# A change to a kernel

A Trainium2 kernel in raw Bass. Each change is traced through the code before it is run; then its result is given, and at the end why.

## The inputs

From the reference program:

~~~python
D_MODEL = 1024
BATCH = 1
SEQ = 512
DEPTH = 2
HEAD_DIM = 64
N_A_LAYERS = DEPTH // 2
N_B_LAYERS = DEPTH - N_A_LAYERS
MAIN_W = (3 * D_MODEL) // 4
DIFF_HEADS = MAIN_W // (2 * HEAD_DIM)
DIFF_W = DIFF_HEADS * 2 * HEAD_DIM
SB_HEADS = MAIN_W // HEAD_DIM
SB_W = SB_HEADS * HEAD_DIM
MEM_HEADS = 4
MEM_LEN = 256
MEM_W = D_MODEL - MAIN_W
MEM_HEAD_DIM = MEM_W // MEM_HEADS
MIX_W = DIFF_W + MEM_W
A_IN = 3 * DIFF_W + MEM_W + MIX_W
B_IN = SB_W + MEM_W + MIX_W
ROPE_DIM = HEAD_DIM // 4
ROPE_THETA = 500000.0
BLOCK = 128
EPS = 1e-6
CHUNK = 64
GM_WIDTH = 1024
GM_GROUPS = 4
GM_BLOCK = 128
MLA_HEADS = 8
MLA_NOPE = 128
MLA_ROPE = 64
MLA_VDIM = 128
MLA_QK_DIM = MLA_NOPE + MLA_ROPE
MLA_Q_RANK = 384
MLA_KV_RANK = 256
MLA_WIDTH = MLA_HEADS * MLA_VDIM
ROPE_THETA_2 = 10000.0
Q_BLOCK = 128
LRU_WIDTH = 1280
LRU_BLOCKS = 16
LRU_BW = LRU_WIDTH // LRU_BLOCKS
LRU_C = 8.0
CONV_W = 4
N_IN = sum(IN_SIZES)
_drawn_inputs = setup_inputs
def setup_inputs(seed=0):
    out = dict(first_inputs(seed))
    for name, value in second_inputs(seed + 1).items():
        if name != "x":
            out[name + "_2"] = value
    return out
def setup_inputs(seed=0):
    import zlib
    import numpy as np
    out = dict(_drawn_inputs(seed))
    spreads = {}
    factors = {'a_q_norm': 4.754,
     'a_k_norm': 4.111,
     'a_lambda_q1': 3.3,
     'a_lambda_k2': 8.0,
     'a_subln': 3.773,
     'kv_norm': 5.679,
     'b_norm': 5.498,
     'mem_norm': 8.0,
     'mem_q_norm': 8.0,
     'mem_k_norm': 8.0,
     'gm_ln_g_2': 40.288,
     'gm_ln_b_2': 42.424,
     'gm_bs_2': 36.8,
     'mla_q_norm_g_2': 23.371,
     'mla_kv_norm_g_2': 22.996,
     'lru_b_a_2': 64.0,
     'lru_b_x_2': 64.0,
     'post_norm_g_2': 23.032,
     'lru_conv_w_2': 4.9,
     'lru_conv_b_2': 8.0,
     'lru_w_a_2': 8.0,
     'lru_w_x_2': 8.0,
     'lru_lambda_2': 8.0,
     'w_proj_c_2': 4.444}
    for name, (base, spread) in spreads.items():
        noise = np.random.default_rng([zlib.crc32(name.encode()), seed]).standard_normal(out[name].shape)
        drawn = base * np.exp(spread * noise) if base else spread * noise
        out[name] = __import__('jax').numpy.asarray(drawn.astype(out[name].dtype))
    for name, factor in factors.items():
        out[name] = (out[name] * factor).astype(out[name].dtype)
    return out
~~~

## The kernel

This version passes the check below. Parts that the changes do not touch are left out, as marked.

~~~python
import math
import numpy as np
import concourse.bass as bass
from concourse import mybir
FP32 = mybir.dt.float32
FP32R = mybir.dt.float32r
INT32 = mybir.dt.int32
BF16 = mybir.dt.bfloat16
ACT = mybir.ActivationFunctionType
ALU = mybir.AluOpType
AX_X = mybir.AxisListType.X
P = 128
SEQ, DM = 512, 1024
KT = DM // P
TB = SEQ // P
HD = 64
# ... lines 17 to 21 left out
MH = 4
LAYERS = 2
LH = 8
QR, KVR = 3, 2
LW = 1280
LT = LW // P
LB = 80
# ... lines 29 to 39 stand in the diff
    out = []
    for l in range(2):
        out += names(f"mem{l}.k", 2) + names(f"mem{l}.v", 2)
    for s in ("a", "b"):
        if s == "a":
            out += names("a.q", MT) + names("a.k", MT) + names("a.v", 6)
        else:
# ... lines 47 to 49 left out
def branch_out(s, blocks):
    out, at = [], 0
    for d in range(KT):
        out.append(f"{s}.merge{d}")
        while at * 8 < blocks * (d + 1):
            out.append(f"{s}.proj{at}")
            at += 1
    return out
def layer_stream():
    out = names("cq", QR) + names("ckv", KVR) + ["kr"] + names("zb", LH) + names("uv", 2) + names("up", 7)
    out += branch_out("b", 8)
    out += names("gv", 8)
# ... lines 62 to 68 stand in the diff
SLOTS = NF + LAYERS * NL
def columns(parts):
    at, out = 0, {}
    for name, n in parts:
        out[name] = at
        at += n
    return out, at
FIRST_COLS, N_FIRST = columns([("a_norm", 8), ("kv_norm", 8), ("b_norm", 8), ("mem_norm", 16), ("a_q", 1),
                               ("a_k", 1), ("subln", 1), ("mem_q", 2), ("mem_k", 2), ("lam", 4)])
LAYER_COLS, N_LAYER = columns([("pre", 8), ("cq", QR), ("ckv", KVR), ("post", 8), ("conv", 4 * LT),
                               ("conv_b", LT), ("b_a", LT), ("b_x", LT), ("lam", LT)])
# ... lines 80 to 83 left out
class Signals:
# ... lines 85 to 88 left out
    def sem(self, kind):
        if kind not in self.sems:
            self.sems[kind] = self.nc.alloc_semaphore(f"{self.section}_{kind}")
            self.counts[kind] = 0
        return self.sems[kind]
    def mark(self, kind, *keys):
        sem = self.sem(kind)
        self.counts[kind] += 1
        for key in keys:
            self.plan[key, self.section] = (kind, self.counts[kind])
        return sem, 1
    def after(self, *key):
        if not self.rehearsed:
            return self.sem("rehearsal"), 1
        kind, count = self.rehearsed[key, self.section]
        return self.sem(kind), count
class Part:
    COUNTED = frozenset("job read sq sq_used sums sums_used std ln_var half_var_used std_used raw raw_used nrm nrm_used "
                        "turned turned_used gate gate_used score score_used max exp beta rest_of prob ptp pt unit mix "
# ... lines 108 to 112 left out
    def mark(self, kind, *keys):
        return self.signals.mark(kind, *[self.named(k) for k in keys])
    def after(self, *key):
        return self.signals.after(*self.named(key))
def build(nc, stream, x_in, mem_in, pos_in, const_in, tables_in, first_in, layer_in, rows_in, ws_in, out, plans):
    base = -(-nc.sbuf_base // 64) * 64
    cursor = [0]
    def place(name, at, shape, dt=FP32):
        size = int(np.prod(shape[1:]))
        assert base + 4 * (at + size) <= nc.sbuf_usable_end, name
        return nc.alloc_sbuf_tensor_at(name, shape, dt, offset=base + 4 * at)
    def sb(name, shape, dt=FP32):
        at = cursor[0]
        cursor[0] += -(-int(np.prod(shape[1:])) // 8) * 8
        return place(name, at, shape, dt)
# ... lines 128 to 135 left out
    lcols = sb("lcol", [P, LAYERS, N_LAYER])
    at_sq = cursor[0]
    sq = sb("sq", [P, 2, SEQ])
# ... lines 139 to 141 left out
    tmp = sb("tmp", [P, SEQ])
# ... lines 143 to 145 left out
    lam8 = sb("lam8", [P, 2, LT])
# ... lines 147 to 152 left out
    y = sb("y", [P, LT, 2, SEQ], FP32R)
    at_0 = cursor[0]
    at_1 = at_y + 2 * MT * SEQ + TB * MAIN
    km, vm = place("km", at_1, [P, 2, 2, MEM]), place("vm", at_1 + 1024, [P, 2, 2, MEM])
    qm, yf1 = place("qm", at_1 + 2048, [P, 2, SEQ]), place("yf1", at_1 + 3072, [P, KT, SEQ])
    memraw = place("memraw", at_1 + 7168, [P, KT, MEM])
    PT = 1664
    prob1, pt1 = place("prob1", at_raw, [P, 8, SEQ]), place("pt1", at_1 + 7168, [P, 2 * PT + 2 * P])
    pt3 = place("pt3", at_sq, [P, PT])
    q1, k1 = place("q1", at_y, [P, MT, SEQ]), place("k1", at_y + 3072, [P, MT, SEQ])
    v1 = place("v1", at_y + 6144, [P, TB, MAIN])
    yf2, kept = place("yf2", at_0, [P, KT, SEQ]), place("kept", at_0 + 4096, [P, SEQ])
    qr = place("qr", at_0 + 4608, [P, 4, SEQ])
    craw, prob2 = place("craw", at_0 + 6656, [P, QR + KVR, SEQ]), place("prob2", at_0 + 6656, [P, 4, SEQ])
    qn, kn = place("qn", at_h, [P, LH, SEQ]), place("kn", at_h + 4096, [P, LH, SEQ])
    pt2 = place("pt2", at_y, [P, 3 * PT])
    kr, v2 = place("kr", at_y + 5120, [P, SEQ]), place("v2", at_y + 5632, [P, TB, DM])
    merged = place("merged", at_0, [P, KT, SEQ])
    gv = place("gv", at_0 + 4608, [P, TB, DM])
    ws, bs = place("ws", at_0 + 8704, [P, 4, P]), place("bs", at_0 + 9216, [P, 4 * P])
# ... lines 173 to 178 stand in the diff
        return nc.alloc_psum_tensor(name, [P, SEQ], FP32)
    proj = [bank("proj0"), bank("proj1")]
    stat, turned = bank("stat"), bank("turned")
    score = [bank("score0"), bank("score1")]
    ptp, mix = bank("ptp"), bank("mix")
    apart = (score + proj, [ptp, turned])
    beside = (score + [turned, proj[1]], [ptp, ptp])
# ... lines 186 to 191 left out
    def lc(l, name, i=0):
        return lcols[:, l, LAYER_COLS[name] + i:LAYER_COLS[name] + i + 1]
# ... lines 194 to 199 left out
    layers_done = nc.alloc_semaphore("layers_done")
    cols_loaded = nc.alloc_semaphore("cols_loaded")
    rows_loaded = nc.alloc_semaphore("rows_loaded")
    stored = nc.alloc_semaphore("stored")
    signals = Signals(nc, "run", plans)
    first = Part(signals, "first")
    layers = [Part(signals, l) for l in range(LAYERS)]
# ... lines 207 to 212 stand in the diff
    def steps_of(kind):
        return [(t, e, i) for t, hs in enumerate(tiles_of(kind)) for i in range(TB) for e in range(len(hs))]
    def unit_of(kind, t, e):
        return t * len(tiles_of(kind)[0]) + e
    def lead(kind):
        return 3
    def run(kind, ahead, now, after):
        steps = steps_of(kind)
        for z in range(-max(d for _, d in ahead), len(steps) + max(d for _, d in after)):
# ... lines 222 to 240 left out
    def pt_cols(kind, u, kb, a, b):
        at = (SEQ if kind == "mem" else SEQ - P) * kb
        return pt_home(kind, u)[:, at + a:at + b]
    def pt_blocks(kind, u, i, nk):
        wide = SEQ if kind == "mem" else SEQ - P
        if nk == 1:
            return pt_home(kind, u)[:, i * P:i * P + P].unsqueeze(1)
        return pt_home(kind, u)[:, 0:nk * wide].rearrange("p (k q) -> p k q", k=nk)[:, :, i * P:i * P + P] \
            if i * P + P <= wide else pt_last(kind, u, nk, wide)
    def pt_last(kind, u, nk, wide):
        at = SEQ - wide
        return pt_home(kind, u)[:, at:at + nk * wide].rearrange("p (k q) -> p k q", k=nk)[:, :, wide - P:wide]
    def mix_of(kind, e):
        return stat if kind == "mla" and e else mix
# ... lines 255 to 262 left out
    class Counts:
        def __init__(self):
            self.n = dict.fromkeys(("job", "sq", "norm", "turn", "head", "step", "map", "unit", "tile", "gate"), 0)
        def next(self, what):
            self.n[what] += 1
            return self.n[what] - 1
    def sp_program(sp):
# ... lines 270 to 274 left out
        sp.dma_start(tmp[:, :].bitcast(INT32), pos_in[0:1, :].partition_broadcast(P)).then_inc(consts_loaded, 16)
# ... lines 276 to 284 left out
    def pool_program(pool):
        for p in range(SLOTS):
            pool.wait_ge(split_upper, p + 1)
            for a in range(0, SLOT, SLOT // 4):
                b = a + SLOT // 4
                ins = nc.gpsimd.tensor_tensor(lower[:, p % RING, a:b], raw_ring[:, p % RAWS, a:b],
                                              upper[:, p % RING, a:b].bitcast(FP32), ALU.subtract)
            ins.then_inc(split_lower, 1)
    def pe_program(pe):
        class Stream:
# ... lines 295 to 298 left out
            def slot(self, name):
                r = self.at[name] % RING
                return lambda a, b: (upper[:, r, a:b], lower[:, r, a:b])
            def need(self, name):
                p = self.at[name]
                if p not in self.seen:
                    assert p - self.gone < RING, name
                    self.seen.add(p)
                    pe.wait_ge(split_lower, p + 1)
            def finish(self, name):
                self.finish_at(self.at[name] + 1)
            def finish_at(self, p):
                self.done = p
        last_at = {}
        def hold(S, j, b):
            at = j % 2 if b < 2 else b
            if at in last_at:
                pe.wait_ge(*S.after("read", last_at[at]))
            last_at[at] = j
        def mm(o, lhsT, rhs, start, stop):
            return nc.tensor.matmul(o, lhsT, rhs, start=start, stop=stop)
        def products(o, lhsT, rhs, start, stop):
            first_ = nc.tensor.matmul(o, lhsT[0], rhs[0], start=start, stop=False)
            nc.tensor.matmul(o, lhsT[0], rhs[1], start=False, stop=False)
            return first_, nc.tensor.matmul(o, lhsT[1], rhs[0], start=False, stop=stop)
        def both(src, tile, a, b):
            return src[:, tile, 0, a:b], src[:, tile, 1, a:b]
        def release(W, ins):
            if W.done > W.gone:
                ins.then_inc(slots_used, W.done - W.gone)
                W.gone = W.done
        def job_units(S, C, W, pairs, cols=SEQ, at=None):
            j = C.next("job")
            at = j % 2 if at is None else at
            if at in last_at:
                pe.wait_ge(*S.after("read", last_at[at]))
            last_at[at] = j
            for n, (name, lhsT, rhs, key) in enumerate(pairs):
# ... lines 337 to 339 left out
                begun, ins = products(proj[at][:, 0:cols], lhsT, rhs, n == 0, n == len(pairs) - 1)
# ... lines 341 to 345 left out
            ins.then_inc(*S.mark("projected", ("job", j)))
        def job(S, C, W, pairs, cols=SEQ):
            for _ in job_units(S, C, W, pairs, cols):
                pass
# ... lines 350 to 355 left out
        def full(S, C, W, name, src, key, cols=SEQ, release_=True):
# ... lines 357 to 361 left out
        def tokens(S, C, W, slots, src, key, width, blocks, first_tile=0, reads=False):
            j0 = C.n["job"]
            per = SLOT // width
            for n, name in enumerate(slots):
                s = W.slot(name)
                W.need(name)
                for b in range(blocks):
# ... lines 369 to 371 left out
                    for k in range(per):
# ... lines 373 to 375 left out
                        begun, ins = products(o, both(src, tile, b * P, b * P + P), s(k * width, k * width + width),
# ... lines 377 to 379 left out
                    if n == len(slots) - 1:
                        ins.then_inc(*S.mark("projected", ("job", C.next("job"))))
                        plans["released", j0 + b] = W.gone
                    elif reads and b == blocks - 1:
                        ins.then_inc(*S.mark("tiles_read", ("tiles_read", n)))
                W.finish(name)
        def group(S, C, W, slots, src, key):
            j0 = C.n["job"]
            for k in range(KT):
                for b, name in enumerate(slots):
# ... lines 390 to 395 left out
                    begun, ins = products(token_bank(j0 + b, b)[:, :], s(k * P, k * P + P), both(src, k, 0, SEQ),
# ... lines 397 to 399 left out
                    if k == KT - 1:
                        ins.then_inc(*S.mark("projected", ("job", C.next("job"))))
                        plans["released", j0 + b] = W.gone
                        W.finish(name)
        def squares(S, C, weights, n, cols=SEQ, between=None):
# ... lines 405 to 409 left out
            for i in range(n):
# ... lines 411 to 413 left out
                pe.wait_ge(*S.after("sq", t))
                ins = mm(stat[:, 0:cols], weights, sq[:, t % 2, 0:cols], i == 0, i == n - 1)
                ins.then_inc(*S.mark("summed", ("sq_used", t), ("sums", m)))
        def turn(S, C, swap, n):
# ... lines 418 to 421 left out
            mm(turned[:, :], swap, nrm[:, n % 2, :], True, True).then_inc(*S.mark("turned", ("turned", m)))
        def heads(S, C, W, jobs, rotate, cols=SEQ, together=None):
# ... lines 424 to 448 left out
        def attention(S, C, kind, score_ops, value, after=(), gates=None):
# ... lines 450 to 452 left out
            for j in (1, 2):
                pe.wait_ge(*S.after("read", C.n["job"] - j))
            if C.n["turn"]:
                pe.wait_ge(*S.after("turned_used", C.n["turn"] - 1))
            def scores(z, t, e, i):
                if e:
                    return
                n, opened = keys(kind, i), []
# ... lines 461 to 466 left out
                for y_ in range(len(opened[0][1])):
                    for b, ops, mask in opened:
                        ins = mm(scores4[b % 4][:, 0:n], *ops[y_], y_ == 0, y_ == len(ops) - 1 and mask is None)
                        if mask is None:
                            ins.then_inc(*S.mark("scored", ("score", b)))
# ... lines 472 to 475 left out
            def now(z, t, e, i):
# ... lines 477 to 482 left out
                for kb in range(keys(kind, i) // P):
                    ins = nc.tensor.transpose(ptps[s % 2][:, kb * P:kb * P + P], src[:, kb * P:kb * P + P],
                                              c("ident"))
                ins.then_inc(*S.mark("transposed", ("ptp", s)))
# ... lines 487 to 493 left out
            late = []
            def mixing():
# ... lines 496 to 502 left out
                for kb in range(nk):
                    q0 = 0 if kind == "mem" else kb * P
                    for e in heads_:
                        u = u0 + unit_of(kind, t, e)
                        o = mix_of(kind, e)[0 if kind == "mla" else HD * e:P if width == P else HD * e + HD, q0:SEQ]
                        ins = mm(o, value(t, e, kb), pt_cols(kind, u, kb, q0, SEQ), kb == 0, kb == nk - 1)
                ins.then_inc(*S.mark("mixed", *[("unit", u0 + unit_of(kind, t, e)) for e in heads_], ("mix", tile)))
# ... lines 510 to 517 left out
        S, C = first, Counts()
        W = Stream()
# ... lines 520 to 572 left out
        for l in range(LAYERS):
# ... lines 574 to 587 left out
            def up(n0, n, first_in_):
                pairs = []
# ... lines 590 to 607 left out
            W.finish("up6")
# ... lines 609 to 611 left out
            def mla_ops(t, e, i, m, n):
                hd, lo = 2 * t + e, HD * e
                return [(qn[:, hd, i * P:i * P + P], kn[:, hd, 0:n]),
                        (qr[lo:lo + HD, t, i * P:i * P + P], kr[lo:lo + HD, 0:n])], mask_of("chunk")
            pe.wait_ge(*S.after("sums_used", C.n["norm"] - 1))
            attention(S, C, "mla", mla_ops, lambda t, e, kb: v2[:, kb, (2 * t + e) * P:(2 * t + e) * P + P])
            pe.wait_ge(*S.after("mix_used", C.n["tile"] - 1))
            def out_and_merge(s, blocks):
                for d in range(KT):
                    full(S, C, W, f"{s}.merge{d}", h, (lambda k: ("h2", k)) if s == "b" and d == 0 else None, release_=False)
                    pairs = []
                    for k in range(blocks):
                        n = blocks * d + k
                        w = W.slot(f"{s}.proj{n // 8}")
                        pairs.append((f"{s}.proj{n // 8}", w(n % 8 * P, n % 8 * P + P), both(y, k, 0, SEQ),
                                      ("y", s, k) if d == 0 else None))
                    job(S, C, W, pairs)
                    after = [f"{s}.proj{blocks * (d + 1) // 8}", f"{s}.merge{d + 1}"] if d < KT - 1 else []
                    W.finish_at(min([W.at[n] for n in after] or [W.at[f"{s}.proj{blocks - 1}"] + 1]))
# ... lines 631 to 633 left out
            def mixed_tokens(d):
# ... lines 635 to 638 left out
                for half in range(2):
                    row = bs_halves[0:1, half, d // 2 * P:d // 2 * P + P]
                    mm(score[d % 2][:, :].rearrange("p (n q) -> p n q", n=TB), one_row[0:1, :],
                       row.unsqueeze(1).broadcast_to((1, TB, P)), half == 0, False)
                for n in range(TB):
                    if d == 0:
                        pe.wait_ge(*S.after("gv", n))
                    ins = mm(score[d % 2][:, n * P:n * P + P], gv[:, n, d * P:d * P + P], ws[:, d // 2, :], False, n == TB - 1)
                ins.then_inc(*S.mark("scored", ("mixed_tokens", d)))
            for d in range(KT):
                full(S, C, W, f"u{d}", h, None)
                full(S, C, W, f"za{d}", h, None)
                if d:
                    mixed_tokens(d - 1)
            mixed_tokens(KT - 1)
# ... lines 654 to 676 stand in the diff
                squares(S, C, c("ones"), KT)
    def act_program(act):
        loaded = [None]
        def tables(name="natural_log_exp_and_others"):
            if loaded[0] != name:
                nc.scalar.preload_act_table_set(name)
                loaded[0] = name
# ... lines 684 to 691 left out
        def next_job(S, C):
            j = C.next("job")
            feed(plans["released", j] + RING)
            return j
        def squares(S, C, srcs, scale, cols=SEQ, jobs=False):
            if jobs:
                next_job(S, C)
            for i, (src, key) in enumerate(srcs):
                if jobs and i + 1 < len(srcs):
                    next_job(S, C)
                t = C.next("sq")
# ... lines 703 to 706 left out
                nc.scalar.activation(sq[:, t % 2, 0:cols], src, ACT.Square).then_inc(*S.mark("squared", ("sq", t)))
            root(S, C, scale, cols)
        def root(S, C, scale, cols=SEQ):
            m = C.next("norm")
            act.wait_ge(*S.after("sums", m))
            if m >= 2:
                act.wait_ge(*S.after("std_used", m - 2))
            tables()
            nc.scalar.activation(std[:, m % 2, 0:cols], stat[:, 0:cols], ACT.Ln, bias=small[:, 0:1], scale=scale)\
# ... lines 716 to 718 left out
            nc.scalar.activation(half_var[:, 0:cols], stat[:, 0:cols], ACT.Identity, bias=small[:, 1:2], scale=-0.5 * scale)\
# ... lines 720 to 723 left out
        def heads(S, C, n, cols=SEQ, together=False):
            for i in range(n + 1):
                if i < n:
                    j, k, t = next_job(S, C), C.next("head"), C.next("sq")
                    bank_ = token_bank(j, i if together and i < 4 else 0)
# ... lines 729 to 731 left out
                    nc.scalar.activation(raw[:, k % 2, 0:cols], bank_[:, 0:cols], ACT.Copy)\
# ... lines 733 to 735 left out
                    nc.scalar.activation(sq[:, t % 2, 0:cols], bank_[:, 0:cols], ACT.Square)\
                        .then_inc(*S.mark("squared", ("sq", t), ("read", j)))
                if i:
                    root(S, C, 1.0 / HD, cols)
        def take(S, C, dst, func=ACT.Copy, cols=SEQ, keys_=(), waits=(), block=0, bank_=None, used=True, **more):
            j = next_job(S, C)
            if func != ACT.Copy:
                loaded[0] = None
            act.wait_ge(*S.after("job", j))
            for key in waits:
                act.wait_ge(*S.after(*key))
            src = token_bank(j, block) if bank_ is None else bank_
            nc.scalar.activation(dst, src[:, 0:cols], func, **more)\
                .then_inc(*S.mark("taken", *([("read", j)] if used else []), *keys_))
        def take_gate(S, C, func, block=0):
            g = C.next("gate")
            take(S, C, gate[:, g % 2, :], func, keys_=[("gate", g)], block=block,
                 waits=[("gate_used", g - 2)] if g >= 2 else [])
        def attention(S, C, kind, after=((lambda t: None, 1),), gates=None):
# ... lines 755 to 759 left out
            def free(s):
                if s >= 4:
                    act.wait_ge(*S.after("ptp", s - 4))
# ... lines 763 to 770 left out
            def exps(z, t, e, i):
# ... lines 772 to 774 left out
                for m in range(maps(kind)):
                    b = b0 + z * maps(kind) + m
                    act.wait_ge(*S.after("max", b))
                    nc.scalar.activation(prob(s, m)[:, 0:n], scores4[b % 4][:, 0:n], ACT.Exp,
                                         bias=small[:, 16 + b % 4:17 + b % 4], scale=scale,
                                         accum_out=small[:, 20 + b % 4:21 + b % 4])\
                        .then_inc(*S.mark("exps", ("exp", b), ("score_used", b)))
            def now(z, t, e, i):
                s, u = C.next("step"), u0 + unit_of(kind, t, e)
                act.wait_ge(*S.after("ptp", s))
# ... lines 785 to 797 left out
            if kind in ("stick", "mem"):
                act.wait_ge(*S.after("std_used", C.n["norm"] - 1))
# ... lines 800 to 802 left out
        S, C = first, Counts()
# ... lines 804 to 809 left out
        nc.scalar.activation(small[:, 10:12], ptp[:, 0:2], ACT.Exp).then_inc(*S.mark("lam_exps", ("lam_exps",)))
# ... lines 811 to 817 left out
        for l, s in enumerate("ab"):
# ... lines 819 to 831 left out
            def mix_square(t):
                k = C.next("sq")
                act.wait_ge(*S.after("mix", t))
                if k >= 2:
                    act.wait_ge(*S.after("sq_used", k - 2))
                nc.scalar.activation(sq[:, k % 2, :], mix[:, :], ACT.Square)\
                    .then_inc(*S.mark("squared", ("sq", k)))
# ... lines 839 to 854 left out
        for l in range(LAYERS):
            S, loaded[0] = layers[l], None
            for n in range(QR + KVR):
                j, t = next_job(S, C), C.next("sq")
                bank_ = token_bank(j, n if n < 4 else 0)
                act.wait_ge(*S.after("job", j))
                nc.scalar.activation(craw[:, n, :], bank_[:, :], ACT.Copy)\
# ... lines 862 to 864 left out
                nc.scalar.activation(sq[:, t % 2, :], bank_[:, :], ACT.Square)\
                    .then_inc(*S.mark("squared", ("sq", t), ("read", j)))
# ... lines 867 to 869 left out
            def take_head():
                k = C.next("head")
                take(S, C, nrm[:, k % 2, :], keys_=[("nrm", k)], waits=[("nrm_used", k - 2)] if k >= head0 + 2 else [])
            take_head()
            for t in range(LH):
                take(S, C, yf2[:, t, :], ACT.Silu, keys_=[("silu", "b", t)])
            for g in range(2):
                for b in range(TB):
                    take(S, C, v2[:, b, g * 512:g * 512 + 512], keys_=[("values_ready",)], block=b)
            for t in range(LH // 2):
                take_head()
            for t in range(LH):
                take(S, C, qn[:, t, :])
            for t in range(LH):
                take(S, C, kn[:, t, :], keys_=[("heads_ready",)])
            attention(S, C, "mla")
            def out_and_merge():
                for d in range(KT):
                    take_gate(S, C, ACT.Sigmoid)
# ... lines 889 to 894 left out
            for g in range(2):
                for b in range(TB):
                    take(S, C, gv[:, b, g * 512:g * 512 + 512], keys_=[("gv_raw", b, g)], block=b)
            for b in range(TB):
                act.wait_ge(*S.after("gv_var", b))
                loaded[0] = None
                nc.scalar.activation(small[:, 34 + 4 * b:35 + 4 * b], small[:, 33 + 4 * b:34 + 4 * b], ACT.Sqrt,
                                     bias=small[:, 0:1]).then_inc(*S.mark("gv_root", ("gv_std", b)))
            for d in range(KT):
                take(S, C, raw[:, d % 2, :], keys_=[("u", d)], waits=[("u_used", d - 2)] if d >= 2 else [])
# ... lines 905 to 907 left out
            for t in range(LT):
                take(S, C, xpad[:, t % 2, 3:3 + SEQ], keys_=[("xraw", t)],
                     waits=[("xraw_used", t - 2)] if t >= 2 else [("u_used", KT - 1)])
            tables()
            lam = lcols[:, l, LAYER_COLS["lam"]:LAYER_COLS["lam"] + LT]
            nc.scalar.activation(lam8[:, 0, :], lam, ACT.Abs).then_inc(*S.mark("rates", ("rate0",)))
            act.wait_ge(*S.after("rate0"))
            nc.scalar.activation(lam8[:, 0, :], lam8[:, 0, :], ACT.Exp, scale=-1.0).then_inc(*S.mark("rates", ("rate1",)))
# ... lines 916 to 925 stand in the diff
                act.wait_ge(*S.after("gx", t))
                nc.scalar.activation(late[:, t, 0, :], state[:, t, :], ACT.Exp, scale=lam8[:, 1, t:t + 1])\
                    .then_inc(*S.mark("decay", ("a2", t)))
                act.wait_ge(*S.after("a2", t))
                nc.scalar.activation(state[:, t, :], state[:, t, :], ACT.Exp, scale=lam8[:, 0, t:t + 1])\
                    .then_inc(*S.mark("decay", ("a", t)))
            for t in range(LT):
                loaded[0] = None
                act.wait_ge(*S.after("rest", t))
                nc.scalar.activation(late[:, t, 0, :], late[:, t, 0, :], ACT.Sqrt)\
                    .then_inc(*S.mark("decay", ("mult", t)))
            for t in range(LT):
                take_gate(S, C, ACT.Silu, block=t if t < 4 else 0)
            out_and_merge()
            for d in range(KT):
                j, t = next_job(S, C), C.next("sq")
# ... lines 942 to 946 left out
                nc.scalar.activation(sq[:, t % 2, :], proj[j % 2][:, :], ACT.Square)\
                    .then_inc(*S.mark("squared", ("sq", t), ("read", j)))
            root(S, C, 1.0 / DM)
            if l < LAYERS - 1:
                squares(S, C, [(x[:, k, :], ("x", k)) for k in range(KT)], 1.0 / DM)
    def dve_program(dve):
        chain = [0]
        def link(S, ins, *keys_):
            chain[0] += 1
            ins.then_inc(*S.mark("vector", ("v", chain[0]), *keys_))
            dve.wait_ge(*S.after("v", chain[0]))
        step = link
        def inverse(S, C, cols=SEQ):
            m = C.next("norm")
# ... lines 961 to 969 left out
        def split(S, dst, src, *keys_):
            link(S, nc.vector.tensor_copy(dst[:, 0, :], src))
            link(S, nc.vector.tensor_tensor(dst[:, 1, :], src, dst[:, 0, :].bitcast(FP32), ALU.subtract), *keys_)
        def norm_in(S, C, dst, src, gain, tag, inv=None, cols=SEQ, keep=None, free=None):
            m, s = inv or inverse(S, C, cols)
            if keep is not None:
                link(S, nc.vector.tensor_copy(keep, s), ("std_used", m))
# ... lines 977 to 988 left out
            link(S, nc.vector.tensor_copy(kept[:, :], r), ("std_used", m))
        def rotate(S, C, n, dst, *keys_):
            m = C.next("turn")
            t = nrm[:, n % 2, :]
            dve.wait_ge(*S.after("turned", m))
# ... lines 994 to 996 left out
        def heads(S, C, dsts, gains, rotated, ready, cols=SEQ):
# ... lines 998 to 1009 left out
        def attention(S, C, kind, finish, aside=lambda z: None, gates=False):
# ... lines 1011 to 1063 left out
        def gated(S, dst, tile, *key):
            dve.wait_ge(*S.after("mix", tile))
            dve.wait_ge(*S.after("silu", *key))
            link(S, nc.vector.tensor_tensor(dst, mix[:, :], dst, ALU.mult), ("mix_used", tile))
        def gated_pair(S, t, tile):
            dve.wait_ge(*S.after("mix", tile))
# ... lines 1070 to 1073 left out
        S, C = first, Counts()
# ... lines 1075 to 1115 left out
        for l, s in enumerate("ab"):
# ... lines 1117 to 1122 left out
            else:
                inv = norm_in(S, C, h, x, lambda k: fc("kv_norm", k), ("kv",), keep=gate[:, 0, :])
                C.n["job"] += MT + 2 * TB
                last = C.n["job"] - 1
# ... lines 1127 to 1161 left out
        for l in range(LAYERS):
# ... lines 1163 to 1199 left out
            def out_and_merge(s):
                for d in range(KT):
# ... lines 1202 to 1208 left out
                    if s == "b":
                        step(S, nc.vector.tensor_tensor(merged[:, d, :], proj[j % 2][:, :], gate[:, g % 2, :], ALU.mult),
                             ("read", j), ("gate_used", g), ("merged", d))
                    else:
                        link(S, nc.vector.tensor_tensor(tmp[:, :], proj[j % 2][:, :], gate[:, g % 2, :], ALU.mult),
                             ("read", j), ("gate_used", g))
                        link(S, nc.vector.tensor_tensor(merged[:, d, :], merged[:, d, :], tmp[:, :], ALU.add),
# ... lines 1216 to 1218 left out
            link(S, nc.vector.memset(ws[HD:P, :, 0:HD], 0.0))
# ... lines 1220 to 1238 left out
            for d in range(KT):
# ... lines 1240 to 1243 left out
                link(S, nc.vector.tensor_tensor(tmp[:, :], score[d % 2][:, :], raw[:, d % 2, :], ALU.mult),
                     ("mixed_used", d), ("u_used", d))
                dve.wait_ge(*S.after("gate", g))
                link(S, nc.vector.tensor_tensor(tmp[:, :], tmp[:, :], gate[:, g % 2, :], ALU.mult), ("gate_used", g))
                split(S, y[:, d, :, :], tmp[:, :], ("y", "a", d))
            out_and_merge("a")
            link(S, nc.vector.memset(xpad[:, :, 0:3], 0.0), ("xpad_zero",))
            for t in range(LT):
                C.next("job")
                dve.wait_ge(*S.after("xraw", t))
                src, dst = xpad[:, t % 2, :], tmp[:, :]
                link(S, nc.vector.tensor_scalar(dst, src[:, 0:SEQ], lc(l, "conv", t), lc(l, "conv_b", t), ALU.mult, ALU.add))
                for k in range(1, 4):
                    link(S, nc.vector.scalar_tensor_tensor(out=dst, in0=src[:, k:k + SEQ], scalar=lc(l, "conv", LT * k + t),
                                                           in1=dst, op0=ALU.mult, op1=ALU.add),
                         *([("xraw_used", t)] if k == 3 else []))
                split(S, y[:, t, :, :], dst, ("xc", t))
            dve.wait_ge(*S.after("rate2"))
            lam = lcols[:, l, LAYER_COLS["lam"]:LAYER_COLS["lam"] + LT]
            link(S, nc.vector.tensor_scalar(lam8[:, 1, :], lam, -1.0, 0.0, ALU.mult, ALU.max))
            link(S, nc.vector.tensor_tensor(lam8[:, 0, :], lam8[:, 0, :], lam8[:, 1, :], ALU.add))
            link(S, nc.vector.tensor_scalar(lam8[:, 1, :], lam8[:, 0, :], -16.0, None, ALU.mult))
            link(S, nc.vector.tensor_scalar(lam8[:, 0, :], lam8[:, 0, :], -8.0, None, ALU.mult), ("rates",))
            j0 = C.n["job"]
# ... lines 1268 to 1277 stand in the diff
                link(S, nc.vector.tensor_scalar(m, m, -1.0, 1.0, ALU.mult, ALU.add))
                step(S, nc.vector.tensor_scalar(m, m, 0.0, None, ALU.max), ("rest", t))
            for t in range(LT):
                C.next("job")
                g = C.next("gate")
                dve.wait_ge(*S.after("mult", t))
                gx = late[:, t, 1, :]
                link(S, nc.vector.tensor_tensor(gx, gx, late[:, t, 0, :], ALU.mult))
                link(S, nc.vector.tensor_tensor_scan(state[:, t, :], state[:, t, :], gx, 0.0, ALU.mult, ALU.add))
                dve.wait_ge(*S.after("gate", g))
                link(S, nc.vector.tensor_tensor(tmp[:, :], state[:, t, :], gate[:, g % 2, :], ALU.mult),
                     ("gate_used", g))
                split(S, y[:, t, :, :], tmp[:, :], ("y", "c", t))
# ... lines 1291 to 1294 left out
            for d in range(KT):
                dve.wait_ge(*S.after("wo", d))
                link(S, scaled(mixed[:, d, :], mixed[:, d, :], lc(l, "post", d), sd))
                step(S, nc.vector.tensor_tensor(x[:, d, :], x[:, d, :], mixed[:, d, :], ALU.add), ("x", d), ("std_used", m))
            if l < LAYERS - 1:
                next_norm(S, C)
        dve.sem_inc(layers_done, 1)
    with nc.Block() as block:
        @block.sync
        def _(sp):
            sp_program(sp)
        @block.gpsimd
        def _(pool):
            pool_program(pool)
        @block.tensor
        def _(pe):
            pe_program(pe)
        @block.scalar
        def _(act):
            act_program(act)
        @block.vector
        def _(dve):
            dve_program(dve)
def constants():
    f = np.float32
    const = np.zeros((P, N_CONST), f)
    def put(name, a):
        const[:, CONST_COLS[name]:CONST_COLS[name] + a.shape[1]] = a
    i = np.arange(P)
    put("ident", np.eye(P, dtype=f))
    put("ones", np.ones((P, P), f))
    put("heads", (i[:, None] // HD == i[None] // HD).astype(f))
    swap = np.zeros((P, P), f)
    for a in range(P):
        if a % HD < 16:
            swap[a, a // HD * HD + (a % HD + 8) % 16] = 1
    put("swap_a", swap)
    put("swap_b", (i[None] == (i // HD * HD + (i % HD + 32) % HD)[:, None]).astype(f))
    put("causal", np.where(i[:, None] >= i[None], 0, NEG).astype(f))
    put("strict", np.where(i[:, None] > i[None], 0, NEG).astype(f))
# ... lines 1335 to 1340 left out
    tables = np.stack([np.cos(ang), np.sin(ang) * np.where(i % HD < 32, -1, 1)[:, None]], 1).astype(f)
    return const, tables
def full_tiles(w):
    n = w.shape[1] // P
    return w.reshape(KT, P, n, P).transpose(2, 1, 0, 3).reshape(n, P, SLOT)
def token_tiles(w):
    k, n = w.shape
    per = SLOT // n
    return w.reshape(k // P // per, per, P, n).transpose(0, 2, 1, 3).reshape(-1, P, SLOT)
def packed(blocks):
    out = np.zeros((-(-len(blocks) // 8), P, 8, P), np.float32)
    for n, b in enumerate(blocks):
        out[n // 8, :, n % 8] = b
    return out.reshape(-1, P, SLOT)
def cols(*vectors):
    return np.concatenate([np.asarray(v).reshape(-1, P).T for v in vectors], 1)
def lay_out(a):
    f = {}
    def put(into, prefix, tiles):
        for n, t in enumerate(tiles):
            into[f"{prefix}{n}"] = t
    for l in range(2):
        w = a["mem_w_kv"][l]
        put(f, f"mem{l}.k", full_tiles(w[:, :256]))
        put(f, f"mem{l}.v", token_tiles(w[:, 256:]))
    win, kv, bin_ = a["a_w_in"][0], a["w_kv_shared"], a["b_w_in"][0]
    both_maps = lambda w: w.reshape(DM, 2, DH, HD).transpose(0, 2, 1, 3).reshape(DM, 768)
    put(f, "a.q", full_tiles(both_maps(win[:, :768])))
    put(f, "a.k", full_tiles(both_maps(win[:, 768:1536])))
    put(f, "a.v", np.concatenate([token_tiles(win[:, 1536:2048]), token_tiles(win[:, 2048:2304])]))
    put(f, "a.qm", full_tiles(win[:, 2304:2560]))
    put(f, "a.gate", full_tiles(win[:, 2560:]))
    put(f, "a.out", full_tiles(a["a_w_out"][0]))
    put(f, "b.k", full_tiles(kv[:, :768]))
    put(f, "b.v", np.concatenate([token_tiles(kv[:, 768:1280]), token_tiles(kv[:, 1280:])]))
    put(f, "b.q", full_tiles(bin_[:, :768]))
    put(f, "b.qm", full_tiles(bin_[:, 768:1024]))
    put(f, "b.gate", full_tiles(bin_[:, 1024:]))
    put(f, "b.out", full_tiles(a["b_w_out"][0]))
    stream = [f[n] for n in FIRST]
    sizes = (1024, 1024, 1024, 384, 256, 64, 1024, 1280, 1280, 1024, 1024, 1024)
    for l in range(LAYERS):
        f = {}
        u, v, za, cq, ckv, kr, zb, xc, zc, ga, gb, gc = np.split(a["w_in_2"][l], np.cumsum(sizes)[:-1], axis=1)
        put(f, "cq", full_tiles(cq))
        put(f, "ckv", full_tiles(ckv))
        f["kr"] = full_tiles(np.concatenate([kr, kr], 1))[0]
        uq = a["mla_w_uq_2"][l].reshape(QR, P, LH, 192)
        ukv = a["mla_w_ukv_2"][l].reshape(KVR, P, LH, 256)
        for g in range(2):
            f[f"uv{g}"] = ukv[:, :, 4 * g:4 * g + 4, 128:].transpose(1, 0, 2, 3).reshape(P, SLOT)
        blocks = [uq[k, :, 2 * t:2 * t + 2, 128:].reshape(P, P) for t in range(LH // 2) for k in range(QR)]
        blocks += [uq[k, :, t, :128] for t in range(LH) for k in range(QR)]
        blocks += [ukv[k, :, t, :128] for t in range(LH) for k in range(KVR)]
        put(f, "up", packed(blocks))
        put(f, "zb", full_tiles(zb))
# ... lines 1397 to 1416 stand in the diff
        put(f, "wo", full_tiles(a["w_out_2"][l]))
        stream += [f[n] for n in LAYER]
    twice = lambda v: np.concatenate([v, v])
    first_cols = cols(a["a_norm"][0], a["kv_norm"], a["b_norm"][0], a["mem_norm"], twice(a["a_q_norm"][0]),
                      twice(a["a_k_norm"][0]), a["a_subln"][0], twice(a["mem_q_norm"][0]), twice(a["mem_q_norm"][1]),
# ... lines 1422 to 1429 stand in the diff
                         np.broadcast_to(a["gm_bs_2"][:, None], (LAYERS, P, 4, P))], 2)
    const, tables = constants()
    return {
        "stream": np.stack(stream),
        "x_in": a["x"][0].reshape(SEQ, KT, P).transpose(2, 1, 0),
        "mem_in": a["mem"][0].reshape(MEM, KT, P).transpose(2, 1, 0),
        "pos_in": a["positions"].astype(np.int32),
        "const_in": const, "tables_in": tables, "first_in": first_cols, "layer_in": layer_cols,
# ... lines 1438 to 1442 left out
def kernel(**inputs):
    import concourse.bacc as bacc
    from concourse.bass_utils import run_bass_kernel_spmd
    arrays = {n: np.ascontiguousarray(v) for n, v in lay_out({n: np.asarray(v) for n, v in inputs.items()}).items()}
    plans = {}
    for _ in range(2):
        nc = bacc.Bacc("TRN2", target_bir_lowering=False, num_devices=1)
        aps, out = make(nc, arrays)
        build(nc, *aps, out, plans)
    r = run_bass_kernel_spmd(nc, [arrays], core_ids=[0])
    return r.results[0]["out"].transpose(2, 1, 0).reshape(1, SEQ, DM)
~~~

## The check

Each version is built for the chip and then run in the instruction-level simulator with its race detector on. The run must end, and the outputs must be finite and agree with the reference within bounds. A version can fail by a data race, a semaphore race, a deadlock, NaN or inf, wrong values, a read of memory that it has not written, or a refusal by the build. The simulator fills memory that was never written with NaN and refuses most reads of bytes that still belong to an earlier tile. The race detector takes semaphore waits and drains, with what follows from them, as order. Queue order serves between TensorE's matmuls and transposes, except in the row-tile case below; on another engine it does not order a compute instruction's write after an earlier compute instruction's read, whatever the distance. It also counts as data races, when nothing orders them, two engines on one PSUM bank and 32-partition quadrant, reads included; two matmuls from different row tiles of one tiling mode into one bank and quadrant; and two Pool instructions in which different Q7 cores both read or both write the same 16 partitions, the cores being counted from each operand's start partition. A wait on an engine's compute instruction covers its earlier compute instructions. Most reads of SBUF or PSUM bytes last written under another tensor's name are refused, padding included.

## Change 1, to the kernel above

~~~diff
--- before.py
+++ after.py
@@ -29,11 +29,18 @@
 EPS = 1e-6
 LAMBDA_INIT = 0.8 - 0.6 * math.exp(0.0)
 SLOT = 1024
+TERMS = [(0, 0), (0, 1), (1, 0)]
 RAWS, RING = 2, 5
 NEG = -1.0e30
-GATE_BLOCKS = [(i, o) for o in range(LT) for i in range(LT)
-               if any(max(i * P, b * LB) < min(i * P + P, b * LB + LB)
-                      and max(o * P, b * LB) < min(o * P + P, b * LB + LB) for b in range(LW // LB))]
+def lru_channel(t, p):
+    at, k = 8 * (t // 5), t % 5
+    if k == 4:
+        return (at + 4 + p // 32) * LB + 48 + p % 32
+    if k % 2:
+        return (at + k) * LB + p if p < LB else (at + 4 + k) * LB + p - LB
+    return (at + 4 + k) * LB + p if p < 48 else (at + k) * LB + p - 48
+LRU = np.array([lru_channel(t, p) for t in range(LT) for p in range(P)])
+ACROSS = [(0, 0), (0, 2), (1, 0), (1, 2)]
 def names(prefix, n):
     return [f"{prefix}{i}" for i in range(n)]
 def first_stream():
@@ -62,7 +69,7 @@
     for c in range(KT):
         out += [f"u{c}", f"za{c}"]
     out += branch_out("a", 8)
-    out += names("xc", LT) + names("lg", 7) + names("zc", LT) + branch_out("c", LT)
+    out += names("xc", LT) + names("lg", 4) + names("zc", LT) + branch_out("c", LT)
     return out + names("wo", KT)
 FIRST, LAYER = first_stream(), layer_stream()
 NF, NL = len(FIRST), len(LAYER)
@@ -173,6 +180,7 @@
     bs_halves, one_row = place("bs_halves", at_raw + 1024, [P, 2, 4 * P], FP32R), place("one_row", at_var, [P, P], FP32R)
     rows = place("rows", at_y + 8 * 2 * SEQ, [P, 2, DM])
     xpad, state = place("xpad", at_raw, [P, 2, 1024]), place("state", at_0 + 4608, [P, LT, SEQ])
+    ig = place("ig", at_sq, [P, 4, SEQ])
     late = place("late", at_y, [P, LT, 2, SEQ])
     mixed = place("mixed", at_0 + 4608, [P, KT, SEQ])
     def bank(name):
@@ -207,6 +215,8 @@
     N_CONSTS = 6
     def token_bank(j, b):
         return proj[j % 2] if b < 2 else score[b - 2]
+    def lru_bank(j, n):
+        return token_bank(j, n % 8) if n % 8 < 4 else [ptp, mix, turned, stat][n - 4]
     def tiles_of(kind):
         return {"diff": [[u] for u in range(DH)], "stick": [[2 * t, 2 * t + 1] for t in range(MT)],
                 "mem": [[2 * t, 2 * t + 1] for t in range(2)], "mla": [[2 * t, 2 * t + 1] for t in range(LH // 2)]}[kind]
@@ -654,23 +664,71 @@
             out_and_merge("a", KT)
             for t in range(LT):
                 full(S, C, W, f"xc{t}", h, None)
-            for t in range(LT):
-                mine = [n for n, (_, o) in enumerate(GATE_BLOCKS) if o == t]
+            def lru_gates(half):
+                def block(k):
+                    name = f"lg{2 * half + k // 8}"
+                    W.need(name)
+                    return W.slot(name)(k % 8 * P, k % 8 * P + P)
+                def opened(n):
+                    j = C.next("job")
+                    hold(S, j, n if n < 8 else n - 8)
+                    return j, lru_bank(j, n)[:, :]
+                t0 = 5 * half
                 for g in range(2):
-                    at = 2 * mine[0] + g * len(mine)
-                    pairs = []
-                    for k, n in enumerate(mine):
-                        w = W.slot(f"lg{(at + k) // 8}")
-                        pairs.append((f"lg{(at + k) // 8}", w((at + k) % 8 * P, (at + k) % 8 * P + P), both(y, GATE_BLOCKS[n][0], 0, SEQ),
-                                      ("xc", GATE_BLOCKS[n][0])))
-                    job(S, C, W, pairs)
-                    if (at + len(mine)) // 8 > at // 8:
-                        W.finish(f"lg{(at + len(mine)) // 8 - 1}")
-            W.finish("lg6")
+                    jobs = []
+                    for k in range(4):
+                        w = block(5 * g + k)
+                        jobs.append(opened(4 * g + k))
+                        if g == 0:
+                            pe.wait_ge(*S.after("xc", t0 + k))
+                        begun, _ = products(jobs[k][1], w, both(y, t0 + k, 0, SEQ), True, False)
+                        if k == 0:
+                            release(W, begun)
+                        plans["released", jobs[k][0]] = W.gone
+                    w = block(5 * g + 4)
+                    if g == 0:
+                        pe.wait_ge(*S.after("xc", t0 + 4))
+                    for term, (u, v) in enumerate(TERMS):
+                        for k, (j, bank_) in enumerate(jobs):
+                            rows_ = slice(32 * k, 32 * k + 32)
+                            ins = mm(bank_, w[u][rows_, :], y[rows_, t0 + 4, v, :], False, term == 2)
+                            if term == 2:
+                                ins.then_inc(*S.mark("projected", ("job", j)))
+                W.finish(f"lg{2 * half}")
+                jobs = [opened(8), opened(9)]
+                def across(pairs, start, stop):
+                    for n, (g, k) in pairs:
+                        w = block(12 + n)
+                        for term, (u, v) in enumerate(TERMS):
+                            for low in range(2):
+                                rows_ = slice(HD * low, HD * low + HD)
+                                j, bank_ = jobs[(g + low) % 2]
+                                last = stop and (n, term) == (pairs[-1][0], 2)
+                                ins = mm(bank_, w[u][rows_, :], y[rows_, t0 + k + low, v, :],
+                                         start and (n, term) == (pairs[0][0], 0), last)
+                                if start and (n, term, low) == (pairs[0][0], 0, 0):
+                                    release(W, ins)
+                                    for j, _ in jobs:
+                                        plans["released", j] = W.gone
+                                if last:
+                                    ins.then_inc(*S.mark("projected", ("job", j)))
+                                elif (n, term) == (pairs[-1][0], 2):
+                                    ins.then_inc(*S.mark("rows_summed", ("rows_summed", half)))
+                pairs = list(enumerate(ACROSS))
+                across(pairs[0:2], True, False)
+                for g, (j, bank_) in enumerate(jobs):
+                    products(bank_, block(10 + g), both(y, t0 + 4, 0, SEQ), False, False)
+                pe.wait_ge(*S.after("rows_summed", half))
+                across(pairs[2:4], False, True)
+                W.finish(f"lg{2 * half + 1}")
+            for half in range(2):
+                lru_gates(half)
             group(S, C, W, names("zc", 4), h, None)
             for t in range(4, LT):
                 full(S, C, W, f"zc{t}", h, None)
             out_and_merge("c", LT)
+            for at in range(4, 8):
+                pe.wait_ge(*S.after("read", last_at.pop(at)))
             squares(S, C, c("ones"), KT,
                     between=lambda d: full(S, C, W, f"wo{d}", h, (lambda k: ("merged", k)) if d == 0 else None))
             if l < LAYERS - 1:
@@ -916,10 +974,17 @@
             act.wait_ge(*S.after("rate1"))
             nc.scalar.activation(lam8[:, 0, :], lam8[:, 0, :], ACT.Ln, bias=1.0).then_inc(*S.mark("rates", ("rate2",)))
             act.wait_ge(*S.after("rates"))
-            for t in range(LT):
-                take(S, C, state[:, t, :], ACT.Sigmoid, keys_=[("r", t)], bias=lc(l, "b_a", t))
-                take(S, C, sq[:, t % 2, :], ACT.Sigmoid, keys_=[("ig", t)], waits=[("gx", t - 2)] if t >= 2 else [],
-                     bias=lc(l, "b_x", t))
+            act.wait_ge(*S.after("std_used", C.n["norm"] - 1))
+            for half in range(2):
+                t0 = 5 * half
+                for n in range(10):
+                    t = t0 + (n % 4 if n < 8 else 4)
+                    bank_ = lru_bank(C.n["job"], n)
+                    if n in (0, 1, 2, 3, 8):
+                        take(S, C, state[:, t, :], ACT.Sigmoid, keys_=[("r", t)], bias=lc(l, "b_a", t), bank_=bank_)
+                    else:
+                        take(S, C, ig[:, t % 4, :], ACT.Sigmoid, keys_=[("ig", t)],
+                             waits=[("gx", t - 4)] if t >= 4 else [], bias=lc(l, "b_x", t), bank_=bank_)
             tables()
             for t in range(LT):
                 act.wait_ge(*S.after("r", t))
@@ -1268,10 +1333,10 @@
             C.n["job"] += 2 * LT
             for t in range(LT):
                 dve.wait_ge(*S.after("ig", t))
-                dve.wait_ge(*S.after("job", j0 + 2 * min(t + 1, LT - 1) + 1))
+                dve.wait_ge(*S.after("job", j0 + 10 * (t // 5) + 9))
                 link(S, nc.vector.tensor_tensor(tmp[:, :], y[:, t, 0, :].bitcast(FP32), y[:, t, 1, :].bitcast(FP32),
                                                 ALU.add))
-                link(S, nc.vector.tensor_tensor(late[:, t, 1, :], sq[:, t % 2, :], tmp[:, :], ALU.mult), ("gx", t))
+                link(S, nc.vector.tensor_tensor(late[:, t, 1, :], ig[:, t % 4, :], tmp[:, :], ALU.mult), ("gx", t))
             for t in range(LT):
                 m = late[:, t, 0, :]
                 dve.wait_ge(*S.after("a2", t))
@@ -1397,20 +1462,25 @@
         put(f, "gv", np.concatenate([token_tiles(v[:, :512]), token_tiles(v[:, 512:])]))
         put(f, "u", full_tiles(u))
         put(f, "za", full_tiles(za))
-        put(f, "xc", full_tiles(xc))
-        put(f, "zc", full_tiles(zc))
-        wide = []
-        for name in ("lru_w_a_2", "lru_w_x_2"):
-            w = np.zeros((LW, LW), np.float32)
-            for b in range(LW // LB):
-                w[b * LB:b * LB + LB, b * LB:b * LB + LB] = a[name][l, b]
-            wide.append(w)
+        put(f, "xc", full_tiles(xc[:, LRU]))
+        put(f, "zc", full_tiles(zc[:, LRU]))
         blocks = []
-        for t in range(LT):
+        for half in range(2):
+            at = [slice(P * (5 * half + t), P * (5 * half + t) + P) for t in range(5)]
+            wide = []
+            for name in ("lru_w_a_2", "lru_w_x_2"):
+                w = np.zeros((LW, LW), np.float32)
+                for b in range(LW // LB):
+                    w[b * LB:b * LB + LB, b * LB:b * LB + LB] = a[name][l, b]
+                wide.append(w[LRU][:, LRU])
             for w in wide:
-                blocks += [w[i * P:i * P + P, o * P:o * P + P] for i, o in GATE_BLOCKS if o == t]
+                blocks += [w[at[t], at[t]] for t in range(4)]
+                blocks.append(np.concatenate([w[at[4], at[t]][32 * t:32 * t + 32] for t in range(4)], 0))
+            blocks += [w[at[4], at[4]] for w in wide]
+            blocks += [np.concatenate([wide[(g + low) % 2][at[k + low], at[4]][HD * low:HD * low + HD] for low in range(2)], 0)
+                       for g, k in ACROSS]
         put(f, "lg", packed(blocks))
-        for s, g, w in (("a", ga, a["w_proj_a_2"][l]), ("b", gb, a["w_proj_b_2"][l]), ("c", gc, a["w_proj_c_2"][l])):
+        for s, g, w in (("a", ga, a["w_proj_a_2"][l]), ("b", gb, a["w_proj_b_2"][l]), ("c", gc, a["w_proj_c_2"][l][LRU])):
             put(f, s + ".merge", full_tiles(g))
             n = w.shape[0] // P
             put(f, s + ".proj", packed([w[k * P:k * P + P, d * P:d * P + P] for d in range(KT) for k in range(n)]))
@@ -1422,8 +1492,8 @@
                       twice(a["mem_k_norm"][0]), twice(a["mem_k_norm"][1]), twice(a["a_lambda_q1"][0]),
                       twice(a["a_lambda_k1"][0]), twice(a["a_lambda_q2"][0]), twice(a["a_lambda_k2"][0]))
     layer_cols = np.stack([cols(a["pre_norm_g_2"][l], a["mla_q_norm_g_2"][l], a["mla_kv_norm_g_2"][l],
-                                a["post_norm_g_2"][l], a["lru_conv_w_2"][l], a["lru_conv_b_2"][l], a["lru_b_a_2"][l],
-                                a["lru_b_x_2"][l], a["lru_lambda_2"][l]) for l in range(LAYERS)], 1)
+                                a["post_norm_g_2"][l], a["lru_conv_w_2"][l][:, LRU], a["lru_conv_b_2"][l][LRU], a["lru_b_a_2"][l][LRU],
+                                a["lru_b_x_2"][l][LRU], a["lru_lambda_2"][l][LRU]) for l in range(LAYERS)], 1)
     rows = np.stack([np.stack([a["gm_ln_g_2"][l], a["gm_ln_b_2"][l]]) for l in range(LAYERS)])
     rows = np.broadcast_to(rows[:, None], (LAYERS, P, 2, DM))
     ws = np.concatenate([a["gm_ws_2"].transpose(0, 3, 1, 2),
~~~

### Trace

1. The diff, hunk by hunk.
- Constants: `TERMS`, permutation `LRU`, `ACROSS`; `GATE_BLOCKS` goes.
- Stream: `lg` slots 7 to 4.
- `ig` placed at `at_sq`, shape [P, 4, SEQ].
- `lru_bank`: n 0..3 give proj/score, 4..7 give `ptp, mix, turned, stat`, 8 and 9 give proj.
- PE: `lru_gates`, 10 jobs per half, row-tiled matmuls, semaphore `rows_summed`, waits on `last_at` 4..7.
- ACT: new take order, `ig` slots, a `std_used` wait.
- DVE: job wait index, reads `ig`.
- `lay_out`: permuted weights, 16 gate blocks per half, permuted columns.

2. Is `LRU` a permutation with the assumed structure? For half 0, tile 0 holds block 4 channels 0..47 then block 0; tile 1 holds block 1 then block 5 channels 0..47; tile 2 holds block 6 (0..47) then block 2; tile 3 holds block 3 then block 7 (0..47). Tile 4 holds channels 48..79 of blocks 4..7 in rows 32k. All 640 channels appear once. Output tile k takes tile 4 rows 32k..32k+32, as packed. Output tile 4 needs tiles 0 and 2 rows 0..47 (inside low 0) and tiles 1 and 3 rows 80..127 (inside low 1). Bank g gets low 0 of pairs (g,0), (g,2) and low 1 of pairs (1-g,0), (1-g,2), with `wide[(g + low) % 2]` matching `jobs[(g + low) % 2]`. Block count 5+5+2+4 = 16 is two slots per half, and indices `5*g+k`, `10+g`, `12+n` agree with the packing.

3. Ring. `finish(lg0)` is released on the first `across` matmul, after every read of blocks 0..7 in queue order. `finish(lg1)` is released at `k == 0` of half 1. Only two slots are held at once, so `p - self.gone < RING` holds. Jobs total 20, equal to DVE's `2 * LT`.

4. Bank bookkeeping. `hold` uses `j % 2` for b < 2, else b; `lru_bank` picks `proj[j % 2]` for n 0, 1, 8, 9. Consecutive j alternate, so keys and banks agree. Jobs 8 and 9 wait on the reads of jobs 0 and 1; half 1 waits on half 0's reads through `last_at`. The `pop` of 4..7 guards `stat` before `squares`. For first use in a layer, `score` was last read at `mixed_used`, and `ptp`, `mix`, `turned`, `stat` in the attention and norm stages; `pe.wait_ge(("xc", t0 + k))` follows those DVE reads through `link`, and xc depends on ACT's later take of `xraw`. Banks 4..7 are opened in g = 1, behind those waits.

5. Deadlock? DVE `gx` for t < 5 waits job j0+9. ACT take n = 9 (t = 4) waits job 9, then `("gx", 0)`, which needs `ig` 0 (n = 4, done) and job 9. PE job 9 needs only reads of jobs 0 and 1 and its own `rows_summed`. Half 1: takes n = 4..7 need gx 1..4, all available after ig 4; n = 9 needs gx 5, needing ig 5 and job 19. `next_job` feeds slots already released. No cycle forms.

6. `ig` aliasing. It spans 2048 words from `at_sq`; the declarations between `sq` and `tmp` are left out. `pt3` already spans 1664 words there and ACT waits `std_used` in that case, as the new ACT line does. The extent of slot 3 cannot be formed from printed lines. Each `ig` slot is written by ACT under its name before DVE reads it, via `("ig", t)`. Earlier use of `sq` by PE precedes the job waits. Slot reuse is closed by `("gx", t - 4)`. DVE overwrites `y[:, t, 1]` as `late` only after job 9 or 19, the last PE reader of that half's tiles, and a wait covers earlier matmuls.

7. Row tiles in the g loop. The Trainium skill, "PSUM — Partial Sum Buffer", states that different row tiles may not write one bank at the same time and that software must order them. Job k first takes three full-array matmuls, then 32-row tiles at rows 32k, always into bank k alone. Each bank sees one 32-row tile only. Full-array and 32-row matmuls are different tiling modes, so the check's rule on row tiles of one mode does not name them. Operand starts 0, 32, 64, 96 match for `w[u]` and `y`, which "TensorE: Matmul & The Clock Gate" allows. The check's sentence that queue order serves "except in the row-tile case below" leaves a residual doubt about full followed by tiled; the narrower rule is the one stated for matmul pairs.

8. Row tiles in `across`, first call: `ACROSS[0:2]` = (0,0), (0,2), both g = 0. Low 0 goes to `jobs[0]`, low 1 to `jobs[1]`. Each bank gets one 64-row tile. `start` is true for (n, term) = (0, 0) on both lows, so each bank is cleared once, by a matmul with 128 output partitions and 512 columns. Against earlier writes in these proj banks (32-row tiles of jobs 0, 1), `hold` waits on ACT's read, which followed `projected`.

9. Second call: (1,0), (1,2) swap the tiles: low 0 into `jobs[1]`, low 1 into `jobs[0]`. This is a different row tile of the same mode in the same bank, so is it ordered? In the first call `stop` is false, and the branch `elif (n, term) == (pairs[-1][0], 2)` fires for low 0 and for low 1 of n = 1. `mark` runs twice with key `("rows_summed", half)`; the plan entry is overwritten, giving count 2 in half 0, 4 in half 1, and further by twos if the semaphore is shared across layers. `pe.wait_ge(*S.after("rows_summed", half))` therefore waits for the last 64-row matmul, which covers the earlier ones. The increments come from one engine in order, so the wait value is unambiguous. That `rows_summed` passes through `Part.named` correctly rests on omitted lines.

10. One instruction, two increments? `release` in `across` lands on (0, 0, 0), the marks on term 2 of n = 1 or 3; in the g loop `begun` carries only the release. In the second call `last` is true for both lows of n = 3: low 0 marks job 9, low 1 marks job 8. Each is the final write to its bank. ACT waits job 8 (the later count) and then job 9. DVE's wait on job 9 does not directly cover the very last matmul, which reads `y[64:128, t0 + 3, 0, :]`; DVE writes only `late[:, t, 1, :]`, plane 1. The plane-1 reads (term 1) precede job 9's mark. ACT's write of `late[:, t, 0, :]` follows its own wait on job 8 and 18, which orders plane 0.

11. After the gates. `group` for `zc` uses proj and score banks; its hold lines are left out. Half 0 to half 1 proj reuse waits on reads of jobs 8 and 9.

12. Weighing. No printed line yields a fault: values, banks, slots and waits close. The riskiest new access is the swap of 64-row tiles between the two proj banks, closed by `pe.wait_ge(*S.after("rows_summed", half))` at the second increment. Remaining risks are a race flagged between full and tiled matmuls, or `ig` overlapping a live buffer in omitted lines. The forecast is a pass.

Verdict before the run: it passes the check (chance of passing: 66 in 100).

### Result

The version passed the check.

## Why change 1 passed

A near version failed with a data race:

~~~text
PsumBankConflict: PSUM bank conflict (core 0): PE WRITE(proj1) and the earlier PE WRITE(proj1) both use PSUM bank 1, partitions 0-31, and nothing orders them: the earlier instruction is PE instruction #5093 and engine PE is only synchronized with PE instructions through #5055. PSUM collision: two Tensor Engine matmuls from different row tiles (stationary operands at SBUF partitions 64 and 0, tiling mode 64x128) write the same PSUM bank quadrant (partitions 0-127 and 0-127) without ordering. The PE array runs different row tiles of one tiling mode concurrently; on trn2 this is NRT error 1004 (PSUM_COLLISION) at 4 or more fp32 columns per matmul and silently wrong sums at 1-2 columns.
[cut]
~~~

From that version to this one:

~~~diff
--- before.py
+++ after.py
@@ -41,5 +41,5 @@
     return (at + 4 + k) * LB + p if p < 48 else (at + k) * LB + p - 48
 LRU = np.array([lru_channel(t, p) for t in range(LT) for p in range(P)])
-ACROSS = [(0, 0), (1, 0), (0, 2), (1, 2)]
+ACROSS = [(0, 0), (0, 2), (1, 0), (1, 2)]
 def names(prefix, n):
     return [f"{prefix}{i}" for i in range(n)]
@@ -697,19 +697,28 @@
                 W.finish(f"lg{2 * half}")
                 jobs = [opened(8), opened(9)]
+                def across(pairs, start, stop):
+                    for n, (g, k) in pairs:
+                        w = block(12 + n)
+                        for term, (u, v) in enumerate(TERMS):
+                            for low in range(2):
+                                rows_ = slice(HD * low, HD * low + HD)
+                                j, bank_ = jobs[(g + low) % 2]
+                                last = stop and (n, term) == (pairs[-1][0], 2)
+                                ins = mm(bank_, w[u][rows_, :], y[rows_, t0 + k + low, v, :],
+                                         start and (n, term) == (pairs[0][0], 0), last)
+                                if start and (n, term, low) == (pairs[0][0], 0, 0):
+                                    release(W, ins)
+                                    for j, _ in jobs:
+                                        plans["released", j] = W.gone
+                                if last:
+                                    ins.then_inc(*S.mark("projected", ("job", j)))
+                                elif (n, term) == (pairs[-1][0], 2):
+                                    ins.then_inc(*S.mark("rows_summed", ("rows_summed", half)))
+                pairs = list(enumerate(ACROSS))
+                across(pairs[0:2], True, False)
                 for g, (j, bank_) in enumerate(jobs):
-                    begun, _ = products(bank_, block(10 + g), both(y, t0 + 4, 0, SEQ), True, False)
-                    if g == 0:
-                        release(W, begun)
-                    plans["released", j] = W.gone
-                for n, (g, k) in enumerate(ACROSS):
-                    w = block(12 + n)
-                    for term, (u, v) in enumerate(TERMS):
-                        for low in range(2):
-                            rows_ = slice(HD * low, HD * low + HD)
-                            j, bank_ = jobs[(g + low) % 2]
-                            last = n == 3 and term == 2
-                            ins = mm(bank_, w[u][rows_, :], y[rows_, t0 + k + low, v, :], False, last)
-                            if last:
-                                ins.then_inc(*S.mark("projected", ("job", j)))
+                    products(bank_, block(10 + g), both(y, t0 + 4, 0, SEQ), False, False)
+                pe.wait_ge(*S.after("rows_summed", half))
+                across(pairs[2:4], False, True)
                 W.finish(f"lg{2 * half + 1}")
             for half in range(2):
~~~

The weakest place is the pair of proj banks for jobs 8 and 9, each of which sums matmuls from both 64-row tiles through `jobs[(g + low) % 2]`. The Trainium skill, "PSUM — Partial Sum Buffer", states that different row tiles may not write one bank at the same time and that software must order them. The message states the same rule and the same error 1004.

With `ACROSS = [(0, 0), (0, 2), (1, 0), (1, 2)]` the first `across` call has g = 0 throughout, so each bank takes one row tile. The tiles swap banks once per half, behind `pe.wait_ge(*S.after("rows_summed", half))`, whose count is that of the last 64-row matmul of the first call.

The near version has `ACROSS = [(0, 0), (1, 0), (0, 2), (1, 2)]` in one loop with no wait. At n = 0, low 1 (partition 64) writes `jobs[1]`; at n = 1, low 0 (partition 0) writes `jobs[1]` too. That fits the message: proj1, operands at partitions 64 and 0, mode 64x128. The message gives no source lines, so this pair is likely, with #5093 a low 1 matmul of n = 0. The old order swaps three times per half; the new order lets a single wait suffice. The pass is a simulator result; the chip is not run.

The trace in hindsight. The forecast was right. Step 9 decided it: the swap of row tiles is closed by "waits for the last 64-row matmul", count 2 in half 0 and 4 in half 1 of the first layer; step 8 showed one tile per bank before it. One clause of step 6 is false: job 9 or 19 is not "the last PE reader of that half's tiles", since the last matmul of the second `across` call marks job 8 or 18, as step 10 says. The order that step 6 claims still holds, because that last matmul reads only plane 0 of `y`. No other step is found false. The result settles, for the simulator only, step 7's doubt about a full-array matmul followed by a tiled one in the same bank, and step 6's doubt about the 2048 words of `ig`. Steps 4, 6, 9 (`Part.named`) and 11 rested in part on left-out lines, as did step 5's remark on the feeding in `next_job`.

To carry over. Where a change adds row-tiled matmuls that accumulate in PSUM, list for each bank the start partitions of the operands in issue order. At each change of row tile within one tiling mode, look for a semaphore wait or a drain that covers the earlier tile's last matmul into that bank, directly or through what follows from it, since TensorE queue order does not cover it.
